# Two-layer transformer trunk: stick-breaking, latent and banded attention, gated feed-forward

A Trainium2 kernel in Tile, and a series of changes to it. Each change is traced through the code, then its result is given.

The kernel runs two mixers, each followed by a gated feed-forward, over 1024 tokens held as two halves of 512 columns. Operands are split into a rounded high part and a remainder, and `mm3` issues three matmuls into PSUM for each pair of operand tiles. In the feed-forward, `Seven` forms each 2 by 2 block product from seven block products, whose weight blocks `Pair` loads into four `wr` slots for `t` = 0 and four `vr` slots for `t` = 1, while `todo` interleaves the products of neighbouring blocks. Activations live in a heap of 60 slots under tag `u`, and PSUM is shared out by `bank`, `banks` and `out_bank`. Data dependences between tile accesses, together with the slot counts and the order of first writes within a tag, order the engines and the DMAs.

## The inputs

The reference program's inputs, by name, type and shape:

~~~text
x: float32 [1, 1024, 1024]
ev_w_in: float32 [1, 1024, 2208]
ev_g_cq: float32 [1, 384]
ev_w_uq: float32 [1, 384, 768]
ev_g_ckv: float32 [1, 256]
ev_w_ukv: float32 [1, 256, 1024]
ev_w_out: float32 [1, 1024, 1024]
od_w_qkv: float32 [1, 1024, 3072]
od_rel_bias: float32 [1, 16, 513]
od_w_out: float32 [1, 1024, 1024]
g_mix: float32 [2, 1024]
g_ffn: float32 [2, 1024]
w_gate: float32 [2, 1024, 2816]
w_up: float32 [2, 1024, 2816]
w_down: float32 [2, 2816, 1024]
g_final: float32 [1024]
~~~

## The kernel

This version passes the check below. Parts that the changes do not touch are left out, as marked.

~~~python
from contextlib import ExitStack, contextmanager
import numpy as np
import concourse.bass as bass
import concourse.tile as tile
from concourse import mybir
from concourse._compat import with_exitstack
F32 = mybir.dt.float32
F32R = mybir.dt.float32r
AF = mybir.ActivationFunctionType
ALU = mybir.AluOpType
AX = mybir.AxisListType
P = 128
S = 1024
D = 1024
KD = D // P
HALF = 512
FT = 22
GROUPS = [3, 3, 3, 2]
NEG = -(2.0 ** 100)
ZMAX = 88.0
MM_US = 0.216
HEAP = 60
LOADS = 4
AHEAD = 2
LAG = 2
G_MIX0, G_FFN0, G_MIX1, G_FFN1, G_FIN, G_CQ, G_CKV, G_N = 0, 8, 16, 24, 32, 40, 43, 45
MIX0_TEMPS = {"a": (4, 1024), "b": (3, 1024), "c": (4, 1024), "f": (3, 512)}
BAND_TEMPS = {"a": (3, 1024), "b": (2, 1024), "f": (2, 512), "bias": (3, 1280), "t": (2, 512), "y": (4, 512)}
FFN_TEMPS = {"vr": (4, 512), "vh": (4, 512), "vl": (4, 512), "s": (4, 512), "e": (9, 512)}
class Stream:
    def __init__(self):
        self.h = [[], []]
        self.u = [([], []), ([], [])]
        self.acc = [None, None]
        self.r = [None, None]
        self.rc = [None, None]
        self.ops = {x: [] for x in ("11", "21", "22", "t1", "t2", "t3", "t4")}
class Weight:
    def __init__(self, parts, per=HALF):
        self.parts, self.per = parts, per
    def at(self, c, n):
        hi, lo = self.parts[c // self.per]
        cs = slice(c % self.per, c % self.per + n)
        return hi[:, cs], lo[:, cs]
class Pair:
    def __init__(self, trunk, t, n, srcs):
        self.k, self.t, self.n = trunk, t, n
        self.srcs, self.raw = srcs, {}
    def load(self, *names):
        for x in names:
            self.raw[x] = self.k.wtile(self.t, "r", F32)
            self.k.nc.sync.dma_start(self.raw[x][:, :self.n], self.srcs[x])
    def sums(self):
        self.load("21", "22")
        tt, n, r = self.k.nc.vector.tensor_tensor, self.n, self.raw
        cut = lambda x: x[:, :n]
        r["s1"], r["s2"] = self.k.tmp("s"), self.k.tmp("s")
        tt(cut(r["s1"]), cut(r["21"]), cut(r["22"]), ALU.add)
        tt(cut(r["s2"]), cut(r["s1"]), cut(r["11"]), ALU.subtract)
        tt(cut(r["21"]), cut(r["11"]), cut(r["21"]), ALU.subtract)
        tt(cut(r["12"]), cut(r["12"]), cut(r["s2"]), ALU.subtract)
        r["s3"], r["s4"] = r["21"], r["12"]
    def operand(self, name):
        if name in ("11", "12"):
            self.load(name)
        k, n = self.k, self.n
        hi, lo = k.wtile(self.t, "h", F32R), k.wtile(self.t, "l", F32R)
        k.split(self.raw[name][:, :n], hi[:, :n], lo[:, :n])
        if name == "12":
            self.sums()
        return Weight([(hi, lo)])
class Seven:
    USES = {"1": ("11", "11"), "2": ("12", "21"), "6": ("s2", "t2"), "5": ("s1", "t1"), "7": ("s3", "t3"),
            "4": ("22", "t4"), "3": ("s4", "22")}
    def __init__(self, trunk, make, moving, put):
        self.k, self.make, self.moving, self.put = trunk, make, moving, put
        self.pairs = None
        self.y, self.z = [None, None], [None, None]
    def step(self, p, t):
        k = self.k
        if self.pairs is None:
            self.pairs = [self.make(i) for i in range(2)]
            self.x = k.banks()
        a, b = self.USES[p]
        w, xs = self.pairs[t].operand(a), self.moving(b)
        if p == "2":
            self.y[t] = k.out_bank()
        if p == "5":
            self.z[t] = k.bank()
        ps = self.y[t] if p == "2" else self.z[t] if p in "53" else self.x[:, t, :]
        for i, (xh, xl) in enumerate(xs):
            wh, wl = w.at(i * P, P)
            k.mm3(ps, wh, wl, xh, xl, p in "125" and i == 0, i == len(xs) - 1, p in "6743")
        self.put(p, t, ps)
    def run(self, products):
        for p in products:
            for t in range(2):
                self.step(p, t)
class Trunk:
    def __init__(self, ctx, tc, a):
        self.tc, self.nc, self.a = tc, tc.nc, a
        self.n = 0
        pool = lambda name, bufs, **k: ctx.enter_context(tc.tile_pool(name=name, bufs=bufs, **k))
        self.cp = pool("consts", 1)
        self.wp = pool("weights", 1)
        self.hp = pool("heap", HEAP)
        self.lp = pool("loads", LOADS)
        self.sp = pool("small", 4)
        self.ps = pool("psum", 1, space=bass.MemoryType.PSUM)
        self.dp = pool("spill", 1, space=bass.MemoryType.DRAM)
        self.pending = []
    def nm(self, s):
        self.n += 1
        return f"{s}{self.n}"
    @contextmanager
    def phase(self, name, temps):
        with self.tc.tile_pool(name=name, bufs=1) as self.tp:
            self.temps = temps
            yield
    def unit(self, dt=F32, shape=(P, HALF)):
        return self.hp.tile(list(shape), dt, tag="u", name=self.nm("u"))
    def load(self, src):
        t = self.lp.tile([P, HALF], F32, tag="ld", name=self.nm("ld"))
        self.nc.sync.dma_start(t, src)
        return t
    def tmp(self, role, dt=F32, shape=None):
        bufs, cols = self.temps[role]
        if shape is None:
            shape = (P, 2, HALF) if cols == 1024 else (P, cols)
        return self.tp.tile(list(shape), dt, tag=role, bufs=bufs, name=self.nm(role))
    def bank(self):
        return self.ps.tile([P, HALF], F32, tag="mm", bufs=2, name=self.nm("mm"))
    def banks(self):
        return self.ps.tile([P, 2, HALF], F32, tag="z", bufs=2, name=self.nm("z"))
    def out_bank(self):
        return self.ps.tile([P, HALF], F32, tag="o", bufs=2, name=self.nm("o"))
    def load_consts(self):
        nc, a, cp = self.nc, self.a, self.cp
        self.g = cp.tile([P, G_N], F32, name="gains")
        nc.sync.dma_start(self.g, a["gains"])
        self.eps = cp.tile([P, 1], F32, name="eps")
        nc.vector.memset(self.eps, 1e-6)
        self.ones = cp.tile([P, P], F32, name="ones")
        nc.vector.memset(self.ones, 1.0)
        self.ident = cp.tile([P, P], F32, name="ident")
        nc.gpsimd.affine_select(out=self.ident, in_=self.ones, pattern=[[1, P]], compare_op=ALU.is_equal,
                                fill=0.0, base=0, channel_multiplier=-1)
        raw = self.tmp("f")
        nc.gpsimd.affine_select(out=raw[:, 0:P], in_=self.ones, pattern=[[-1, P]], compare_op=ALU.is_ge,
                                fill=0.0, base=0, channel_multiplier=1)
        nc.vector.memset(raw[:, P:2 * P], 1.0)
        nc.vector.memset(raw[:, 2 * P:], 0.0)
        self.masks = cp.tile([P, HALF], F32R, name="masks")
        nc.vector.tensor_copy(self.masks, raw)
        self.tri, self.carry_ones = self.masks[:, 0:P], self.masks[:, P:2 * P]
        self.zeros = self.masks[:, 2 * P:3 * P]
        self.negblk = cp.tile([4, 4], F32, name="negblk")
        nc.vector.memset(self.negblk, -1.0)
        nc.gpsimd.affine_select(out=self.negblk, in_=self.negblk, pattern=[[1, 4]],
                                compare_op=ALU.is_equal, fill=0.0, base=0, channel_multiplier=-1)
    def eng(self, e):
        return self.nc.gpsimd if e[0] == "p" else self.nc.vector
    def round_to(self, eng, hi, src):
        if eng[0] == "a":
            self.nc.scalar.copy(hi, src)
        else:
            self.eng(eng).tensor_copy(hi, src)
    def rest(self, eng, lo, src, hi):
        self.eng(eng).tensor_tensor(lo, src, hi.bitcast(F32), ALU.subtract)
    def split(self, src, hi, lo, eng_hi="act", eng_lo="pool"):
        self.round_to(eng_hi, hi, src)
        self.rest(eng_lo, lo, src, hi)
    def wtile(self, t, part, dt):
        if t:
            return self.tmp("v" + part, dt)
        return self.wp.tile([P, HALF], dt, tag="w" + part, bufs=4, name=self.nm("w" + part))
    def weight(self, src, n=1024, eng_hi="act", eng_lo="pool", into=None):
        parts = []
        for c in range(0, n, HALF):
            w = min(HALF, n - c)
            raw = self.wtile(0, "r", F32)
            hi, lo = into[c // HALF] if into else (self.wtile(0, "h", F32R), self.wtile(0, "l", F32R))
            self.nc.sync.dma_start(raw[:, :w], src[:, c:c + w])
            self.split(raw[:, :w], hi[:, :w], lo[:, :w], eng_hi, eng_lo)
            parts.append((hi, lo))
        return Weight(parts)
    def mm3(self, out, wh, wl, xh, xl, first, last, onto=False):
        mm = self.nc.tensor.matmul
        mm(out, wh, xh, start=first, stop=False, skip_group_check=onto)
        mm(out, wh, xl, start=False, stop=False, skip_group_check=onto)
        mm(out, wl, xh, start=False, stop=last, skip_group_check=onto)
    def dense(self, out, w, x, ks, m=P):
        for i, k in enumerate(ks):
            self.mm3(out, *w.at(k * m, m), x[0][k], x[1][k], i == 0, i == len(ks) - 1)
            yield 3 * MM_US
    def now(self, gen):
        for _ in gen:
            pass
    def square_sum(self, acc, t, eng="dve"):
        n = t.shape[-1]
        if acc is None:
            acc = self.unit()[:, :n]
            self.nc.scalar.square(acc, t)
            return acc
        sq = self.unit()[:, :n]
        self.nc.scalar.square(sq, t)
        self.eng(eng).tensor_tensor(acc, acc, sq, ALU.add)
        return acc
    def use_exp_ln(self):
        self.tc.keep_in_program_order(self.nc.scalar.preload_act_table_set("natural_log_exp_and_others"))
    def rstd(self, acc, dim, ps=None):
        nc = self.nc
        n = acc.shape[-1]
        ps = (self.out_bank() if ps is None else ps)[:, :n]
        nc.tensor.matmul(ps, self.ones, acc, start=True, stop=True)
        v, l, r = (self.unit()[:, :n] for _ in range(3))
        nc.scalar.activation(l, ps, AF.Ln, bias=self.eps, scale=1.0 / dim)
        nc.vector.tensor_scalar(v, ps, -0.5 / dim, -0.5e-6, ALU.mult, ALU.add)
# ... lines 219 to 222 left out
        return r
    def feed(self, s, hf, t, gi, eng="dve"):
        g = self.g[:, gi:gi + 1]
        hi, lo = self.unit(F32R), self.unit(F32R)
        self.nc.scalar.activation(hi, t, AF.Identity, scale=g)
        self.nc.vector.scalar_tensor_tensor(lo, t, g, hi.bitcast(F32), ALU.mult, ALU.subtract)
        s.u[hf][0].append(hi)
        s.u[hf][1].append(lo)
        s.acc[hf] = self.square_sum(s.acc[hf], t, eng)
    def close(self, s, hf, dim=D, columns=False):
        ps = self.out_bank()
        s.r[hf] = self.rstd(s.acc[hf], dim, ps)
        if columns:
            self.columns(s, hf, ps)
    def columns(self, s, hf, ps):
        nc = self.nc
        for b in range(4):
            nc.tensor.matmul(ps[:, b:b + 1], s.r[hf][0:1, b * P:(b + 1) * P], self.ones[0:1, 0:1],
                             start=True, stop=True)
        s.rc[hf] = self.sp.tile([P, 4], F32, tag="rc", name=self.nm("rc"))
        nc.vector.tensor_copy(s.rc[hf], ps[:, 0:4])
    def halves(self, tiles):
        return [tuple(t[:, c:c + HALF] for t in tiles) for c in (0, HALF)]
    def start(self, vts, proj):
# ... lines 247 to 249 left out
        x0 = self.load(a["x"][0, 0])
        vw[0] = self.weight(a["w_vb"][0], eng_lo="dve")
        psv, psq, pss = [None, None], [None, None], [None, None]
        def token_values(hf, k):
            n = 8 * hf + k
            self.feed(s, hf, self.load(a["x"][hf, k]) if n else x0, G_MIX0 + k, "pool")
            if n < 2:
                qk[n] = self.weight(a["w_qkb"][n], eng_hi=("act", "dve")[n], eng_lo="dve",
                                    into=self.halves([self.tmp("a", F32R, (P, 1024)) for _ in range(2)]))
            if n == 3:
                vw[1] = self.weight(a["w_vb"][1], eng_hi="dve", eng_lo="dve")
            if k == 0:
                psv[hf] = self.banks()
# ... lines 263 to 267 left out
        def query_key(hf, k):
            if k == 0:
                psq[hf] = [self.bank(), self.bank()]
            for i in range(2):
                self.mm3(psq[hf][i], *qk[i].at(k * P, P), s.u[hf][0][k], s.u[hf][1][k], k == 0, k == KD - 1)
        def root(hf):
            pss[hf] = self.out_bank()
            s.r[hf] = self.rstd(s.acc[hf], D, pss[hf])
        def put(hf):
            for i in range(2):
                self.sb_put(i, psq[hf][i], s.r[hf], proj)
            self.columns(s, hf, pss[hf])
            for b in range(2):
                self.put_values(s, psv[hf][:, b, :], 4 * hf + 2 * b, 256, vts)
# ... lines 282 to 287 left out
    def spill(self, name):
        return [[self.dp.tile([P, HALF], F32, name=f"{name}{h}_{k}") for k in range(KD)] for h in range(2)]
    def out_loads(self, o_row, last, parts):
        for k in range(KD):
            if k != last:
                t, hi, lo = self.load(o_row[k]), self.unit(F32R), self.unit(F32R)
                self.split(t, hi, lo, "act", "pool" if k % 2 else "dve")
                parts[k] = hi, lo
                yield
    def out_half(self, hf, w, parts, resid, goff, ks, s, h_d):
        nc = self.nc
        o = [x[0] for x in parts], [x[1] for x in parts]
# ... lines 300 to 311 left out
        if hf == 0:
            self.blocks(s, hf, goff)
    def parted(self, t, eng="dve"):
        hi, lo = self.unit(F32R), self.unit(F32R)
        self.split(t, hi, lo, "act", eng)
        return hi, lo
# ... lines 318 to 339 left out
    def ffn(self, layer, s, goff, h_d, parts, hold, done):
# ... lines 341 to 345 left out
        spill = [{x: self.dp.tile([P, HALF], F32, name=f"f{layer}_{i}_{x}") for x in names(i)} for i in range(npair)]
        def hidden(i):
            gate = {}
            h = {}
            def make(t):
                w = a[("w_gate", "w_up")[t]][layer]
                return Pair(self, t, HALF, {x + y: w[2 * i + (x == "2"), :, (y == "2") * HALF:][:, :HALF]
                                            for x in "12" for y in "12"})
            def found(t, name, src, out):
                if t == 0:
                    nc.scalar.activation(out, src, AF.Silu)
                    gate[name] = out
                else:
                    eng = nc.vector if name == "21" else nc.gpsimd
                    eng.tensor_tensor(out, src, gate[name], ALU.mult)
                    h[name] = out
            kept = {}
            def put(p, t, ps):
                if p in "165":
                    c = kept[p, t] = self.lp.tile([P, HALF], F32, tag="ld", name=self.nm("ld")) if p == "1" else self.tmp("e")
                    nc.scalar.copy(c, ps)
                if p in "23":
                    c = kept["1" if p == "2" else "6", t]
                    tt(c, ps, c, ALU.add)
                    found(t, "11" if p == "2" else "12", c, c)
                if p == "7":
                    c = kept["5", t]
                    tt(c, ps, c, ALU.add)
                    found(t, "22", c, c)
                if p == "4":
                    found(t, "21", ps, self.tmp("e") if t == 0 else gate["21"])
                if p == "3" and t == 1:
                    if i < plain:
                        for x, (y, op, v) in {"t1": ("12", ALU.subtract, "11"), "t2": ("22", ALU.subtract, "t1"),
                                              "t3": ("22", ALU.subtract, "12"), "t4": ("21", ALU.subtract, "t2")}.items():
                            h[x] = self.tmp("e")
                            tt(h[x], h[y], h[v], op)
                    for x in names(i):
                        nc.sync.dma_start(spill[i][x], h[x])
            return Seven(self, make, lambda b: s.ops[b], put)
        hs = [[None] * KD, [None] * KD]
        def total(hf, m):
            if hs[hf][m] is None:
                hs[hf][m] = self.unit()
                nc.sync.dma_start(hs[hf][m], h_d[hf][m])
            return hs[hf][m]
        def part(i, x, eng="dve"):
            return self.parted(self.load(spill[i][x]), eng)
        def cols(i0, c):
            return 2 * i0 * P, c * P
        def down(i0, c, rnd, ops):
            c0, n = cols(i0, c)
            def make(t):
                m = 2 * (2 * rnd + t)
                return Pair(self, t, n, {x + y: a["w_down"][layer, m + (x == "2"), :, c0 + (y == "2") * n:][:, :n]
                                         for x in "12" for y in "12"})
            def moving(b):
                if b not in ops:
                    ops[b] = [part(i, b) for i in range(i0, i0 + c)]
                return ops[b]
            kept = {}
            def put(p, t, ps):
                m = 2 * (2 * rnd + t)
                add = lambda h, x, eng=nc.vector: eng.tensor_tensor(h, x, h, ALU.add)
                if p in "16":
                    kept[p, t] = self.tmp("e")
                    nc.scalar.copy(kept[p, t], ps)
                if p == "2":
                    add(total(0, m), ps)
                    add(total(0, m), kept["1", t], nc.gpsimd)
                if p == "5":
                    add(total(1, m + 1), ps)
                if p == "7":
                    add(total(1, m + 1), ps)
                if p == "4":
                    add(total(0, m + 1), ps)
                if p == "3":
                    add(total(1, m), ps)
                    add(total(1, m), kept["6", t], nc.gpsimd)
            return Seven(self, make, moving, put)
        todo = [hidden(i) for i in range(npair)]
        i0 = 0
        for c in GROUPS[:-1]:
            ops = {}
            todo += [down(i0, c, rnd, ops) for rnd in range(2)]
            i0 += c
        todo[0].step("1", 0)
        self.blocks(s, 1, goff)
        s.h = hs
        todo[0].step("1", 1)
        todo[0].run("2")
        todo[1].run("1")
        for n, sv in enumerate(todo):
            sv.run("657")
            if n < len(todo) - 1:
                todo[n + 1].run("12" if n else "2")
            sv.run("43")
        c = GROUPS[-1]
        c0, n = cols(i0, c)
        h1 = [[[], []], [[], []]]
        for hf in range(2):
            for x in range(2):
                for i in range(i0, i0 + c):
                    hi, lo = part(i, f"{x + 1}{hf + 1}")
                    h1[hf][0].append(hi)
                    h1[hf][1].append(lo)
        wsrc = lambda m: a["w_down"][layer, m, :, c0:c0 + 2 * c * P]
        def add(w, hf, m, cs=slice(0, HALF)):
            ps = self.bank()[:, 0:cs.stop - cs.start]
            x = [t[:, cs] for t in h1[hf][0]], [t[:, cs] for t in h1[hf][1]]
            self.now(self.dense(ps, w, x, range(2 * c)))
            tt(hs[hf][m][:, cs], ps, hs[hf][m][:, cs], ALU.add)
        self.use_exp_ln()
        held = []
        for n, (hf, cs) in enumerate(parts):
            for m in range(KD):
                while hold and len(held) < min(m + 3, KD):
                    held.append(self.weight(wsrc(len(held)), 2 * c * P, into=[(self.unit(F32R), self.unit(F32R))]))
                add(held[m] if hold else self.weight(wsrc(m), 2 * c * P), hf, m, cs)
                done(n, m)
    def step(self, *stages):
        keep = []
        for st in self.pending:
            st.pop(0)()
            if st:
                keep.append(st)
        stages[0]()
        if len(stages) > 1:
            keep.append(list(stages[1:]))
        self.pending = keep
    def flush(self):
        while self.pending:
            keep = []
            for st in self.pending:
                st.pop(0)()
                if st:
                    keep.append(st)
            self.pending = keep
# ... lines 484 to 494 left out
    def values(self, wsrc, s, kper, nk, ng, vts, hfs):
        nc = self.nc
        u = s.u
        ws = [self.weight(x, eng_lo="dve") for x in wsrc]
        ncol = ng * 256
        per = HALF // ncol
        for b0 in range(4 * hfs[0], 4 * hfs[-1] + 4, per):
            ps = self.bank()
            for b in range(per):
                hf, r = divmod(b0 + b, 4)
                ts = slice(r * P, (r + 1) * P)
                for k in range(nk):
                    wh, wl = ws[k // kper].at(k % kper * ncol, ncol)
                    self.mm3(ps[:, b * ncol:(b + 1) * ncol], u[hf][0][k][:, ts], u[hf][1][k][:, ts],
                             wh, wl, k == 0, k == nk - 1)
                    yield 3 * MM_US * ncol / HALF
            self.put_values(s, ps, b0, ncol, vts)
    def put_values(self, s, ps, b0, ncol, vts):
        for g in range(ncol // P):
            if b0 % 4 == 0:
                vts[g].append(self.unit(F32, (P, 4, P)))
            for b in range(b0, b0 + HALF // ncol):
                hf, r = divmod(b, 4)
                v, q = vts[g][hf][:, r, :], ps[:, (b - b0) * ncol + g * P:][:, :P]
                self.nc.scalar.activation(v, q, AF.Identity, scale=s.rc[hf][:, r:r + 1])
    def weighted(self, o, vt, j, w, cs, first, last):
        for e in range(2):
            rh = slice(64 * e, 64 * e + 64)
            self.nc.tensor.matmul(o[rh, cs], vt[j // 4][:, j % 4, rh], w[:, e, cs], start=first, stop=last)
    def sb_project(self, p, s, out):
        for i in range(2):
            w = self.weight(self.a["w_qkb"][2 * p + i], eng_hi="dve", eng_lo="dve")
            for hf in range(2):
                ps = self.bank()
                yield from self.dense(ps, w, s.u[hf], range(KD))
                self.sb_put(i, ps, s.r[hf], out)
    def sb_put(self, i, ps, r, out):
        nc = self.nc
        qq, kk, kl = out
        t = self.unit()
        nc.vector.scalar_tensor_tensor(t, ps, 1.0 if i else 0.125, r, ALU.mult, ALU.mult)
        x, y, l = (self.unit(F32R) for _ in range(3))
        self.split(t, x, l, "act", "dve")
        move = lambda dst, rd, src, rs: nc.sync.dma_start(dst[rd, :].bitcast(F32), src[rs, :].bitcast(F32))
        up, down = slice(0, 64), slice(64, 128)
        move(y, down, x, down)
        move(y, up, x if i else l, down)
        move(x, down, x if i else l, up)
        for e in range(2):
            (qq, kk)[i][e].append((x, y)[e])
        if i:
            kl.append(l)
    def sb_attend(self, p, proj, vt, o_d):
        for hf in range(2):
            st = {}
            for j in range(4 * hf + 3, -1, -1):
                self.sb_step(p, hf, j, proj, vt, st, o_d)
                yield 1.0 if j < 4 * hf else 1.0 - 0.244 * (j - 4 * hf)
    def sb_step(self, p, hf, j, proj, vt, st, o_d):
        nc = self.nc
        mm = nc.tensor.matmul
        qq, kk, kl = proj
        kh, r = divmod(j, 4)
        ks = slice(r * P, (r + 1) * P)
        diag = kh == hf
        top = j == 4 * hf + 3
        c0 = r * P if diag else 0
        cs = slice(c0, HALF)
        x = {}
        def causal(t):
            nc.gpsimd.affine_select(out=t, in_=t, pattern=[[0, 2], [1, P]], compare_op=ALU.is_gt,
                                    fill=0.0, base=0, channel_multiplier=-1)
        def scores():
            z = self.banks()
            for e in range(2):
                rh = slice(64 * e, 64 * e + 64)
                mm(z[:, e, cs], kk[e][kh][:, ks], qq[e][hf][:, cs], start=True, stop=False)
                mm(z[:, e, cs], kl[kh][rh, ks], qq[e][hf][rh, cs], start=False, stop=True)
            zc, t = self.tmp("a"), self.tmp("b")
            nc.vector.tensor_scalar(zc[:, :, cs], z[:, :, cs], ZMAX, None, ALU.min)
            nc.scalar.activation(t[:, :, cs], zc[:, :, cs], AF.Exp)
            nc.scalar.activation(t[:, :, cs], t[:, :, cs], AF.Ln, bias=1.0)
            nc.vector.tensor_tensor(t[:, :, cs], t[:, :, cs], zc[:, :, cs], ALU.max)
            if diag:
                causal(t[:, :, c0:c0 + P])
            sh, sl = self.tmp("c", F32R), self.tmp("c", F32R)
            nc.scalar.copy(sh[:, :, cs], t[:, :, cs])
            for e in range(2):
                self.rest(("dve", "pool")[e], sl[:, e, cs], t[:, e, cs], sh[:, e, cs])
            x.update(zc=zc, sh=sh, sl=sl)
        def weights():
            if top:
                st["carry"] = self.tmp("b", F32R)
                nc.gpsimd.memset(st["carry"].bitcast(F32), 0.0)
            carry = st["carry"]
            b = self.banks()
            for e in range(2):
                mm(b[:, e, cs], self.tri, x["sh"][:, e, cs], start=True, stop=False)
            if not top:
                for e in range(2):
                    mm(b[:, e, cs], self.carry_ones[0:33, :], carry[0:33, e, cs], start=False, stop=False)
            for e in range(2):
                mm(b[:, e, cs], self.tri, x["sl"][:, e, cs], start=False, stop=True)
            if j > 0:
                nc.scalar.copy(carry[0:1, :, cs], b[0:1, :, cs])
                nc.vector.tensor_tensor(carry[32:33, :, cs], b[0:1, :, cs], carry[0:1, :, cs].bitcast(F32),
                                        ALU.subtract)
            w = x["zc"]
            nc.vector.tensor_tensor(w[:, :, cs], w[:, :, cs], b[:, :, cs], ALU.subtract)
            nc.scalar.activation(w[:, :, cs], w[:, :, cs], AF.Exp)
            if diag:
                causal(w[:, :, c0:c0 + P])
        def outputs():
            if top:
                st["o"] = self.out_bank()
                mm(st["o"], self.zeros, self.masks, start=True, stop=False)
            self.weighted(st["o"], vt, j, x["zc"], cs, False, j == 0)
            if j == 0:
                ot = self.tmp("f")
                nc.scalar.copy(ot, st["o"])
                nc.sync.dma_start(o_d[hf][4 + p], ot)
        idle = [lambda: None] * (LAG - 1)
        self.step(scores, *idle, weights, *idle, outputs)
    def mla_latent(self, tiles, s, raw):
        nc, a = self.nc, self.a
        for i in tiles:
            w = self.weight(a["w_c"][i], eng_lo="dve")
            for hf in range(2):
                ps = self.bank()
                yield from self.dense(ps, w, s.u[hf], range(KD))
                t = self.unit()
                nc.vector.tensor_tensor(t, ps, s.r[hf], ALU.mult)
                raw[i // 3][hf].append(t)
    def mla_norm(self, g, raw, s):
        for hf in range(2):
            for k, t in enumerate(raw[g][hf]):
                self.feed(s, hf, t, (G_CQ, G_CKV)[g] + k)
                yield
            self.close(s, hf, (384, 256)[g], g == 1)
            yield
    def rope_key(self, s):
        nc, a = self.nc, self.a
        self.cs, self.kc = [], []
        w = self.weight(a["w_c"][5], eng_lo="dve")
        for hf in range(2):
            cs = self.unit()
            nc.sync.dma_start(cs, a["rope"][hf])
            self.cs.append(cs)
            ps = self.bank()
            yield from self.dense(ps, w, s.u[hf], range(KD))
            c, t, b = self.unit(), self.unit(), self.unit()
            nc.gpsimd.tensor_tensor(c[64:128, :], cs[64:128, :], s.r[hf][64:128, :], ALU.mult)
            self.rope(t, b, ps, c, 64)
            kc = self.unit()
            nc.sync.dma_start(kc[32:64, :], a["qc"])
            nc.sync.dma_start(kc[96:128, :], a["kc"])
# ... lines 651 to 653 left out
    def rope(self, t, b, ps, cs, lo):
        nc = self.nc
        nc.vector.tensor_tensor(t[lo:96, :], ps[lo:96, :], cs[lo:96, :], ALU.mult)
        nc.vector.tensor_tensor(b[64:96, :], ps[96:128, :], cs[96:128, :], ALU.mult)
        nc.vector.tensor_tensor(t[64:96, :], t[64:96, :], b[64:96, :], ALU.add)
    def mla_keys(self, p, s, out, role, hfs):
        nc, a = self.nc, self.a
        w = self.weight(a["w_uk"][p], 256)
        for hf in hfs:
            ps = self.bank()
            yield from self.dense(ps, w, s.u[hf], range(2))
            for e in range(2):
                rh = slice(64 * e, 64 * e + 64)
                hi, lo = self.unit(F32R), self.unit(F32R)
                t = self.tmp(role, F32, (P, HALF))
# ... lines 669 to 685 left out
    def mla_project(self, p, cq, ckv, out, role="c", hfs=(0, 1)):
        yield from self.mla_keys(p, ckv, out[1], role, hfs)
        for e in range(2):
            yield from self.mla_query(2 * p + e, cq, out[0][e], role, hfs)
    def neg_max_rows(self, m2, nh, dsts):
        nc = self.nc
        m = self.sp.tile([P, 2, 4], F32, tag="m", name=self.nm("m"))
# ... lines 693 to 700 left out
    def mla_max(self, hf, proj):
        nc = self.nc
        qs, ks = proj
        m2 = self.sp.tile([P, 2, 4, 2], F32, tag="m2", name=self.nm("m2"))
# ... lines 705 to 715 left out
        yield
    def soft_step(self, lag, scores, cs, st, vt, j, first, last, dest):
        x = {}
        def front():
# ... lines 720 to 733 left out
        def back():
            if first:
                st["o"] = self.out_bank()
            self.weighted(st["o"], vt, j, x["ex"], cs, first, last)
            if last:
                self.soft_finish(st["o"], st["esum"], *dest)
        self.step(front, *[lambda: None] * (lag - 1), back)
    def soft_finish(self, o, esum, row, k, keep):
# ... lines 742 to 751 left out
        if keep:
            hi, lo = self.unit(F32R), self.unit(F32R)
            self.split(ot, hi, lo, "dve", "dve")
            row[k] = (hi, lo)
        else:
            nc.sync.dma_start(row[k], ot)
    def mla_attend(self, p, hf, proj, vt, o_d):
        nc = self.nc
        mm = nc.tensor.matmul
        qs, ks = proj
        st = {}
        nj = 4 * hf + 4
        for j in range(nj):
            kh, r = divmod(j, 4)
            bs = slice(r * P, (r + 1) * P)
            diag = kh == hf
            cs = slice(r * P if diag else 0, HALF)
            kr = 104 if diag else 100
            def scores(ex, kh=kh, bs=bs, cs=cs, kr=kr):
                z = self.banks()
                for e in range(2):
                    qh, ql = qs[e][hf]
                    kth, ktl = ks[e][kh]
                    mm(z[:, e, cs], kth[0:kr, bs], qh[0:kr, cs], start=True, stop=False)
                    mm(z[:, e, cs], kth[0:96, bs], ql[0:96, cs], start=False, stop=False)
                    mm(z[:, e, cs], ktl[0:96, bs], qh[0:96, cs], start=False, stop=True)
                nc.scalar.activation(ex[:, :, cs], z[:, :, cs], AF.Exp, scale=96 ** -0.5)
            self.soft_step(2 * LAG, scores, cs, st, vt, j, j == 0, j == nj - 1, (o_d[hf], p, p == 3))
            yield 1.0 if not diag else 1.0 - 0.25 * r
    def band_project(self, p, s, out, hfs=(0, 1)):
        nc, a = self.nc, self.a
        for i in range(2):
            w = self.weight(a["w_qk1"][2 * p + i], eng_hi="dve", eng_lo="dve" if p == 0 else "pool")
            for hf in hfs:
                ps = self.bank()
# ... lines 787 to 789 left out
                for e in range(2):
                    x, y = self.unit(F32R), self.tmp("y", F32R) if i and e == 0 else self.unit(F32R)
                    rh = slice(64 * e, 64 * e + 64)
                    rl = slice(64 - 64 * e, 128 - 64 * e)
                    self.split(t[rh, :], x[rh, :], (x[rl, :], y[0:64, :])[i == 0], "act", "dve")
                    if i == 0:
                        nc.sync.dma_start(x[rl, :].bitcast(F32), x[rh, :].bitcast(F32))
                    else:
                        nc.scalar.copy(y[0:64, :], t[rh, :])
                        nc.gpsimd.memset(y[64:68, :].bitcast(F32), 1.0)
                    out[i][e].append((x, y))
    def band_bias(self, p, name):
        nc, a = self.nc, self.a
        t = self.tmp("bias", F32, (P, 2, 640))
        for e in range(2):
            nc.sync.dma_start(t[:, e, :], a[name][2 * p + e])
        nc.gpsimd.memset(t[64:128, :, 0:64], NEG)
        nc.gpsimd.memset(t[0:64, :, 576:640], NEG)
        return t
    def band_max(self, hf, proj, tq):
        nc = self.nc
        qs, ks = proj
        m2 = self.sp.tile([P, 2, 4, 2], F32, tag="m2", name=self.nm("m2"))
        for r in range(4):
            i = 4 * hf + r
            for kh in range(hf + 1):
                b0 = max(i - 4, 4 * kh)
                b1 = min(i, 4 * kh + 3)
                n = (b1 - b0 + 1) * P
                k0 = (b0 - 4 * kh) * P
                y0 = (b0 - i + 4) * P
                z = self.banks()
                for e in range(2):
                    rh = slice(64 * e, 64 * e + 64)
                    nc.tensor.matmul(z[:, e, :n], qs[e][hf][0][rh, r * P:(r + 1) * P], ks[e][kh][0][rh, k0:k0 + n],
                                     start=True, stop=True)
                for e in range(2):
                    nc.vector.tensor_tensor_reduce(out=z[:, e, :n], in0=z[:, e, :n], in1=tq[:, e, y0:y0 + n],
                                                   op0=ALU.add, op1=ALU.max, scale=1.0, scalar=-3.0e38,
                                                   accum_out=m2[:, e, r, kh:kh + 1])
            yield
        self.neg_max_rows(m2, hf + 1, [qs[e][hf][1][64:68, :] for e in range(2)])
        yield
    def band_attend(self, p, hf, proj, tk, vt, o_d):
        nc = self.nc
        mm = nc.tensor.matmul
        qs, ks = proj
        st = {}
        order = [0, 1, 2, 3] if hf == 0 else [3, 4, 5, 6, 7, 2, 1, 0]
        for n, j in enumerate(order):
            kh, r = divmod(j, 4)
            bs = slice(r * P, (r + 1) * P)
            i0, i1 = max(j, 4 * hf), min(j + 4, 4 * hf + 3)
            cs = slice((i0 - 4 * hf) * P, (i1 - 4 * hf + 1) * P)
            xs = slice((i0 - j) * P, (i1 - j + 1) * P)
            def scores(ex, kh=kh, bs=bs, cs=cs, xs=xs):
                z = self.banks()
                for e in range(2):
                    mm(z[:, e, cs], ks[e][kh][0][:, bs], qs[e][hf][0][:, cs], start=True, stop=False)
                    mm(z[:, e, cs], ks[e][kh][1][0:68, bs], qs[e][hf][1][0:68, cs], start=False, stop=True)
                nc.vector.tensor_tensor(ex[:, :, cs], z[:, :, cs], tk[:, :, xs], ALU.add)
                nc.scalar.activation(ex[:, :, cs], ex[:, :, cs], AF.Exp)
            self.soft_step(LAG, scores, cs, st, vt, j, n == 0, n == len(order) - 1, (o_d[hf], p, p == 7))
            yield 1.0 - 0.25 * (3 - i1 + i0)
    def with_max(self, steps, maxes, skip, every=1):
        for n, w in enumerate(steps):
            if n >= skip and (n - skip) % every == 0:
                next(maxes, None)
            yield w
        for _ in maxes:
            pass
    def chain(self, *gens):
        for g in gens:
            yield from g
    def free(self, gen):
        for _ in gen:
            yield 0.0
    def ending(self, gen):
        yield from gen
        self.flush()
    def mixer0(self, h_d):
        nc, a = self.nc, self.a
        o_d = self.spill("o0_")
        out = Stream()
        ks = [4, 5, 6, 7, 0, 1, 2, 3]
        half = lambda hf: self.out_half(hf, a["w_out0"], o_p[hf], lambda hf, m: a["x"][hf, m], G_FFN0, ks, out, h_d)
        with self.phase("mix0", MIX0_TEMPS):
            self.load_consts()
# ... lines 878 to 885 left out
            def prepare():
                yield from self.mla_latent([0, 1, 2], u, raw)
                yield from self.with_max(self.mla_latent([3, 4], u, raw), self.mla_norm(0, raw, cq), 0, 4)
                for hf in range(2):
                    nc.vector.tensor_tensor(self.cs[hf], self.cs[hf], cq.r[hf], ALU.mult)
                queries = self.chain(*[self.mla_query(e, cq, mla[0][e], "f", (0, 1)) for e in range(2)])
                yield from self.with_max(queries, self.mla_norm(1, raw, ckv), 2, 2)
                yield from self.values([a["w_uv"][0]], ckv, 2, 2, 2, va, [0, 1])
                yield from self.mla_keys(0, ckv, mla[1], "f", (0, 1))
                yield from self.free(self.mla_max(0, mla))
# ... lines 896 to 929 left out
    def mixer1(self, u, h_d, h2_d):
# ... lines 931 to 952 left out
                def late(p=p, nxt=nxt):
                    nonlocal tqn, tkn
                    tqn, tkn = self.band_bias(p + 1, "bias_q"), self.band_bias(p + 1, "bias_k")
                    yield from self.band_max(0, nxt, tqn)
# ... lines 957 to 972 left out
        return out
    def run(self):
        nc, a = self.nc, self.a
        self.use_exp_ln()
        h_d, h1_d, h2_d = (self.spill(f"h{i}_") for i in range(3))
        s = self.mixer0(h_d)
        nxt = Stream()
        def to_mixer1(hf, m):
            h = s.h[hf][m]
            self.feed(nxt, hf, h, G_MIX1 + m)
            nc.sync.dma_start(h1_d[hf][m], h)
            if m == KD - 1:
                self.close(nxt, hf, columns=True)
        with self.phase("ffn0", FFN_TEMPS):
            self.ffn(0, s, G_FFN0, h_d, [(hf, slice(0, HALF)) for hf in range(2)], False, to_mixer1)
        s = self.mixer1(nxt, h1_d, h2_d)
        parts = [(0, slice(0, HALF)), (1, slice(0, HALF // 2)), (1, slice(HALF // 2, HALF))]
        acc = [None] * len(parts)
        def finish(n):
            hf, cs = parts[n]
            r = self.rstd(acc[n], D)
            per = HALF // (cs.stop - cs.start)
            for k0 in range(0, KD, per):
                y = self.unit()
                for k in range(k0, k0 + per):
                    h = s.h[hf][k][:, cs]
                    eng = nc.vector if n == 2 and k % 3 != 1 else nc.gpsimd
                    eng.tensor_tensor(y[:, (k - k0) * (HALF // per):][:, :HALF // per], h, r, ALU.mult)
                nc.sync.dma_start(a["y"][hf, k0:k0 + per, :, cs].rearrange("k p c -> p k c"),
                                  y.rearrange("p (k c) -> p k c", k=per))
        def to_out(n, m):
            hf, cs = parts[n]
            h = s.h[hf][m][:, cs]
            acc[n] = self.square_sum(acc[n], h)
            nc.scalar.activation(h, h, AF.Identity, scale=self.g[:, G_FIN + m:G_FIN + m + 1])
            if n and m == 0:
                finish(n - 1)
            if n == len(parts) - 1 and m == KD - 1:
                finish(n)
        with self.phase("ffn1", FFN_TEMPS):
            self.ffn(1, s, G_FFN1, h2_d, parts, True, to_out)
@with_exitstack
def tile_trunk(ctx: ExitStack, tc: tile.TileContext, a):
    Trunk(ctx, tc, a).run()
def _ktiles(w, cols):
    w = w[:, cols]
    kt = w.shape[0] // P
    return np.ascontiguousarray(w.reshape(kt, P, w.shape[1]).transpose(1, 0, 2)).reshape(P, -1)
def _mtiles(w, m=P):
    return np.stack([_ktiles(w, np.arange(i, i + m)) for i in range(0, w.shape[1], m)])
# ... lines 1023 to 1089 left out
def kernel(**inputs):
# ... lines 1091 to 1096 left out
    for name, arr in arrays.items():
        feed[f"in_{name}"] = arr
        args[name] = nc.dram_tensor(f"in_{name}", arr.shape, mybir.dt.from_np(arr.dtype), kind="ExternalInput").ap()
    args["y"] = nc.dram_tensor("out_y", (2, KD, P, HALF), F32, kind="ExternalOutput").ap()
# ... lines 1101 to 1106 left out
~~~

## The check

Each version is built for the chip and then run in the instruction-level simulator with its race detector on. The run must end, and the outputs must be finite and agree with the reference within bounds. A version can fail by a data race (a PSUM bank conflict among them), a semaphore race, a deadlock, NaN or inf, wrong values, a read of memory that it has not written, or a refusal by the build. The simulator fills memory that was never written with NaN and refuses most reads of bytes that still belong to an earlier tile. Tile gives a tile its slot at its first write; tiles of one tag take their slots in the order in which the code first writes them, while other ready work may be reordered; a deadlock over slots is found when the kernel is built.

## Change 1, to the kernel above

~~~diff
--- before.py
+++ after.py
@@ -434,11 +434,11 @@
         s.h = hs
         todo[0].step("1", 1)
         todo[0].run("2")
-        todo[1].run("1")
+        todo[1].run("12")
         for n, sv in enumerate(todo):
             sv.run("657")
-            if n < len(todo) - 1:
-                todo[n + 1].run("12" if n else "2")
+            if 1 <= n < len(todo) - 1:
+                todo[n + 1].run("12")
             sv.run("43")
         c = GROUPS[-1]
         c0, n = cols(i0, c)
~~~

The change moves product `2` of `todo[1]` ahead of products `6`, `5` and `7` of `todo[0]`. Two things are to be checked: whether `out_bank()` gives `todo[1]` banks that `todo[0]` no longer needs, and whether the raw tiles of `todo[1]` get slots of `wr` and `vr` without waiting for reads by `todo[0]` that the code's order of first writes places later.

Tag `o` has `bufs=2`, and product `2` of `todo[0]` takes both as `self.y[0]` and `self.y[1]`. No other product writes `y`, and `put` reads it once in `tt(c, ps, c, ALU.add)`. After that read `todo[1]` can have the banks, so the first place holds.

For `t` = 0 the order in `wr` is now `11`, `12`, `21`, `22` of `todo[0]`, then `11`, `12` of `todo[1]`. `sums()` ends the life of the first `11`, and the `11` of `todo[1]` takes its slot. The next `12` finds four holders. `21` is read as `s3` in product `7`, `22` in product `4`, `12` as `s4` in product `3`, and the `11` of `todo[1]` in its own `sums()`, whose loads come after this `12`.

Each of those three reads is a `split` that writes a new `wh` tile. Tag `wh` must first receive the high part of the `12` of `todo[1]`, and that needs the raw `12`. The raw tile waits for the splits and the splits wait for the raw tile. `vr` and `vh` do the same for `t` = 1, so the build cannot place the tiles.

Verdict: it deadlocks.

Result: the version deadlocked.

~~~text
DeadlockException: Deadlock detected!
Tile wr1401_6349 (needed by I-6350, InstDMACopy from kernel.py::52) is waiting for a slot of tag 'wr' of pool 'weights' (bufs=4); all of that tag's slots are held by wr1376_6246, wr1379_6252, wr1380_6254, wr1393_6309.
Tile vr1409_6380 (needed by I-6381, InstDMACopy from kernel.py::52) is waiting for a slot of tag 'vr' of pool 'ffn0' (bufs=4); all of that tag's slots are held by vr1384_6277, vr1387_6283, vr1388_6285, vr1397_6329.
If the tiles on a line above must be live at the same time, raise bufs= for their tag or give some of them another tag.
  line 1101, in kernel: with tile.TileContext(nc) as tc:
~~~

## Change 2, to the kernel above

This one passes the check and is taken as given; a later change starts from it.

~~~diff
--- before.py
+++ after.py
@@ -534,9 +534,16 @@
         t = self.unit()
         nc.vector.scalar_tensor_tensor(t, ps, 1.0 if i else 0.125, r, ALU.mult, ALU.mult)
         x, y, l = (self.unit(F32R) for _ in range(3))
-        self.split(t, x, l, "act", "dve")
         move = lambda dst, rd, src, rs: nc.sync.dma_start(dst[rd, :].bitcast(F32), src[rs, :].bitcast(F32))
         up, down = slice(0, 64), slice(64, 128)
+        if i:
+            l = [l, self.unit(F32R)]
+            self.round_to("act", x, t)
+            for e, (rows, rest) in enumerate(((up, down), (down, up))):
+                self.rest("dve", l[e][rows, :], t[rows, :], x[rows, :])
+                nc.gpsimd.memset(l[e][rest, :].bitcast(F32), 0.0)
+        else:
+            self.split(t, x, l, "act", "dve")
         move(y, down, x, down)
         move(y, up, x if i else l, down)
         move(x, down, x if i else l, up)
@@ -567,9 +574,8 @@
         def scores():
             z = self.banks()
             for e in range(2):
-                rh = slice(64 * e, 64 * e + 64)
                 mm(z[:, e, cs], kk[e][kh][:, ks], qq[e][hf][:, cs], start=True, stop=False)
-                mm(z[:, e, cs], kl[kh][rh, ks], qq[e][hf][rh, cs], start=False, stop=True)
+                mm(z[:, e, cs], kl[kh][e][:, ks], qq[e][hf][:, cs], start=False, stop=True)
             zc, t = self.tmp("a"), self.tmp("b")
             nc.vector.tensor_scalar(zc[:, :, cs], z[:, :, cs], ZMAX, None, ALU.min)
             nc.scalar.activation(t[:, :, cs], zc[:, :, cs], AF.Exp)
@@ -592,7 +598,7 @@
                 mm(b[:, e, cs], self.tri, x["sh"][:, e, cs], start=True, stop=False)
             if not top:
                 for e in range(2):
-                    mm(b[:, e, cs], self.carry_ones[0:33, :], carry[0:33, e, cs], start=False, stop=False)
+                    mm(b[:, e, cs], self.carry_ones, carry[:, e, cs], start=False, stop=False)
             for e in range(2):
                 mm(b[:, e, cs], self.tri, x["sl"][:, e, cs], start=False, stop=True)
             if j > 0:
@@ -820,8 +826,7 @@
                 y0 = (b0 - i + 4) * P
                 z = self.banks()
                 for e in range(2):
-                    rh = slice(64 * e, 64 * e + 64)
-                    nc.tensor.matmul(z[:, e, :n], qs[e][hf][0][rh, r * P:(r + 1) * P], ks[e][kh][0][rh, k0:k0 + n],
+                    nc.tensor.matmul(z[:, e, :n], qs[e][hf][0][:, r * P:(r + 1) * P], ks[e][kh][0][:, k0:k0 + n],
                                      start=True, stop=True)
                 for e in range(2):
                     nc.vector.tensor_tensor_reduce(out=z[:, e, :n], in0=z[:, e, :n], in1=tq[:, e, y0:y0 + n],
~~~

## Change 3, on top of change 2

~~~diff
--- before.py
+++ after.py
@@ -598,7 +598,7 @@
                 mm(b[:, e, cs], self.tri, x["sh"][:, e, cs], start=True, stop=False)
             if not top:
                 for e in range(2):
-                    mm(b[:, e, cs], self.carry_ones, carry[:, e, cs], start=False, stop=False)
+                    mm(b[:, e, cs], self.carry_ones[0:33, :], carry[0:33, e, cs], start=False, stop=False)
             for e in range(2):
                 mm(b[:, e, cs], self.tri, x["sl"][:, e, cs], start=False, stop=True)
             if j > 0:
@@ -826,7 +826,8 @@
                 y0 = (b0 - i + 4) * P
                 z = self.banks()
                 for e in range(2):
-                    nc.tensor.matmul(z[:, e, :n], qs[e][hf][0][:, r * P:(r + 1) * P], ks[e][kh][0][:, k0:k0 + n],
+                    rh = slice(64 * e, 64 * e + 64)
+                    nc.tensor.matmul(z[:, e, :n], qs[e][hf][0][rh, r * P:(r + 1) * P], ks[e][kh][0][rh, k0:k0 + n],
                                      start=True, stop=True)
                 for e in range(2):
                     nc.vector.tensor_tensor_reduce(out=z[:, e, :n], in0=z[:, e, :n], in1=tq[:, e, y0:y0 + n],
~~~

The change returns the carry matmul to partitions 0 to 32 and the `band_max` matmul to each head's 64 partitions, keeping the padded `kl` tiles. Two things are to be checked: whether every nonzero row of `carry` lies within `carry[0:33]`, and whether `rh` selects matching high parts of `qs` and `ks` that give `m2` a maximum good enough for the softmax shift.

When `top` holds, `nc.gpsimd.memset(st["carry"].bitcast(F32), 0.0)` clears all 128 rows of `carry`. Afterwards only `carry[0:1, :, cs]` and `carry[32:33, :, cs]` are written. The slice `0:33` covers rows 0 to 32, so it includes both; the 95 rows left out hold zeros. `self.carry_ones[0:33, :]` names the same 33 partitions and still has 128 columns, so the sum added to `b` is unchanged.

In `band_project`, `split` puts the high part of head `e` into `x[rh, :]` for `i` = 0 and for `i` = 1, with the `rh` that `band_max` rebuilds. The matmul therefore pairs high part with high part. What leaves `m2` is the product of the query's high part with the key's rounding remainder in `x[rl, :]`, which is small beside the products of the high parts. The shift enters through rows 64 to 67 of `qs[e][hf][1]` against ones in `ks`, so all keys of a query receive the same one. It scales that query's exponentials by one factor, and the largest exponent stays near zero. The diff creates no tile and leaves every `kl` line alone.

Verdict: it passes the check.

Result: the version passed the check.

## Change 4, to the kernel above

~~~diff
--- before.py
+++ after.py
@@ -61,13 +61,13 @@
         tt(cut(r["12"]), cut(r["12"]), cut(r["s2"]), ALU.subtract)
         r["s3"], r["s4"] = r["21"], r["12"]
     def operand(self, name):
+        if name == "s2":
+            self.sums()
         if name in ("11", "12"):
             self.load(name)
         k, n = self.k, self.n
         hi, lo = k.wtile(self.t, "h", F32R), k.wtile(self.t, "l", F32R)
         k.split(self.raw[name][:, :n], hi[:, :n], lo[:, :n])
-        if name == "12":
-            self.sums()
         return Weight([(hi, lo)])
 class Seven:
     USES = {"1": ("11", "11"), "2": ("12", "21"), "6": ("s2", "t2"), "5": ("s1", "t1"), "7": ("s3", "t3"),
@@ -88,9 +88,10 @@
         if p == "5":
             self.z[t] = k.bank()
         ps = self.y[t] if p == "2" else self.z[t] if p in "53" else self.x[:, t, :]
+        first, final = p in "125", p in "243"
         for i, (xh, xl) in enumerate(xs):
             wh, wl = w.at(i * P, P)
-            k.mm3(ps, wh, wl, xh, xl, p in "125" and i == 0, i == len(xs) - 1, p in "6743")
+            k.mm3(ps, wh, wl, xh, xl, first and i == 0, final and i == len(xs) - 1)
         self.put(p, t, ps)
     def run(self, products):
         for p in products:
~~~

The change delays `sums()` until operand `s2` and keeps each PSUM accumulation group open until its last product, without `skip_group_check`. Two things are to be checked: whether `put` may read `self.x` and `self.z` between products of an open group, and whether `wr` and `vr` have slots for `21` and `22` of `todo[0]` after `todo[1]` has loaded its `11`.

Products `1`, `6`, `7`, `4` write `self.x[:, t, :]`, products `5`, `3` write `self.z[t]`, and `2` writes `self.y[t]`. Each is 512 F32 values, one bank, so no two groups share a bank. Starts stay at `1`, `2`, `5`; stops move to `4`, `3`, `2`. The Trainium skill's PSUM page says that the stop flag has no observable effect and that a synchronised read inside an open group is allowed, so on the chip `put` may read there.

For `t` = 0 the order in `wr` is now `11`, `12` of `todo[0]`, `11` of `todo[1]`, then `21`, `22` of `todo[0]` from `sums()` at product `6`. Nothing has freed a slot: the first `11` is still to be read in `sums()`, `12` is held until `s4`, and the other `11` until the `sums()` of `todo[1]`. `21` takes slot four and `22` is the fifth tile.

`s1` needs `22`. `s2` needs `s1`, and `11`, `12` and `21` are held until those results exist. The loads of `todo[1]` that would free its `11` stand behind `22`. `vr` has four slots and the same five tiles, so both tags lock.

Verdict: it deadlocks.

Result: the version deadlocked.

~~~text
DeadlockException: Deadlock detected!
Tile vr1401_6359 (needed by I-6360, InstDMACopy from kernel.py::52) is waiting for a slot of tag 'vr' of pool 'ffn0' (bufs=4); all of that tag's slots are held by vr1372_6226, vr1380_6267, vr1389_6309, vr1400_6357.
Tile wr1394_6331 (needed by I-6332, InstDMACopy from kernel.py::52) is waiting for a slot of tag 'wr' of pool 'weights' (bufs=4); all of that tag's slots are held by wr1324_6091, wr1376_6246, wr1385_6289, wr1393_6329.
If the tiles on a line above must be live at the same time, raise bufs= for their tag or give some of them another tag.
  line 1102, in kernel: with tile.TileContext(nc) as tc:
~~~

## Change 5, to the kernel above

~~~diff
--- before.py
+++ after.py
@@ -26,7 +26,7 @@
 G_MIX0, G_FFN0, G_MIX1, G_FFN1, G_FIN, G_CQ, G_CKV, G_N = 0, 8, 16, 24, 32, 40, 43, 45
 MIX0_TEMPS = {"a": (4, 1024), "b": (3, 1024), "c": (4, 1024), "f": (3, 512)}
 BAND_TEMPS = {"a": (3, 1024), "b": (2, 1024), "f": (2, 512), "bias": (3, 1280), "t": (2, 512), "y": (4, 512)}
-FFN_TEMPS = {"vr": (4, 512), "vh": (4, 512), "vl": (4, 512), "s": (4, 512), "e": (9, 512)}
+FFN_TEMPS = {"vr": (5, 512), "vh": (4, 512), "vl": (4, 512), "s": (4, 512), "e": (9, 512)}
 class Stream:
     def __init__(self):
         self.h = [[], []]
@@ -61,13 +61,13 @@
         tt(cut(r["12"]), cut(r["12"]), cut(r["s2"]), ALU.subtract)
         r["s3"], r["s4"] = r["21"], r["12"]
     def operand(self, name):
+        if name == "s2":
+            self.sums()
         if name in ("11", "12"):
             self.load(name)
         k, n = self.k, self.n
         hi, lo = k.wtile(self.t, "h", F32R), k.wtile(self.t, "l", F32R)
         k.split(self.raw[name][:, :n], hi[:, :n], lo[:, :n])
-        if name == "12":
-            self.sums()
         return Weight([(hi, lo)])
 class Seven:
     USES = {"1": ("11", "11"), "2": ("12", "21"), "6": ("s2", "t2"), "5": ("s1", "t1"), "7": ("s3", "t3"),
@@ -88,9 +88,10 @@
         if p == "5":
             self.z[t] = k.bank()
         ps = self.y[t] if p == "2" else self.z[t] if p in "53" else self.x[:, t, :]
+        first, final = p in "125", p in "243"
         for i, (xh, xl) in enumerate(xs):
             wh, wl = w.at(i * P, P)
-            k.mm3(ps, wh, wl, xh, xl, p in "125" and i == 0, i == len(xs) - 1, p in "6743")
+            k.mm3(ps, wh, wl, xh, xl, first and i == 0, final and i == len(xs) - 1)
         self.put(p, t, ps)
     def run(self, products):
         for p in products:
@@ -184,11 +185,11 @@
             self.split(raw[:, :w], hi[:, :w], lo[:, :w], eng_hi, eng_lo)
             parts.append((hi, lo))
         return Weight(parts)
-    def mm3(self, out, wh, wl, xh, xl, first, last, onto=False):
+    def mm3(self, out, wh, wl, xh, xl, first, last):
         mm = self.nc.tensor.matmul
-        mm(out, wh, xh, start=first, stop=False, skip_group_check=onto)
-        mm(out, wh, xl, start=False, stop=False, skip_group_check=onto)
-        mm(out, wl, xh, start=False, stop=last, skip_group_check=onto)
+        mm(out, wh, xh, start=first, stop=False)
+        mm(out, wh, xl, start=False, stop=False)
+        mm(out, wl, xh, start=False, stop=last)
     def dense(self, out, w, x, ks, m=P):
         for i, k in enumerate(ks):
             self.mm3(out, *w.at(k * m, m), x[0][k], x[1][k], i == 0, i == len(ks) - 1)
~~~

The change delays `sums()` until operand `s2`, adds a fifth `vr` slot, keeps PSUM groups open across products and removes `onto` from `mm3`. Two things are to be checked: whether `wr` and `vr` each hold every raw tile live when `sums()` loads `21` and `22`, and whether the groups in `self.x` and `self.z` accumulate correctly across the reads in `put`.

`FFN_TEMPS` now gives `vr` five slots, but `wtile` still passes `bufs=4` for `wr`. For `t` = 0 the order in `wr` is `11`, `12` of `todo[0]`, `11` of `todo[1]`, then `21`, `22` of `todo[0]` when product `6` calls `sums()`. The first four fill the tag. `22` waits, `s1` needs `22`, and `s2` needs `s1`. The first `11` and `12` are held for `s2`, and `21` for `s1`. The `11` of `todo[1]` waits for loads that stand behind `22`. That circle is closed.

For `t` = 1 all five `vr` tiles get slots, yet its `s1` follows the `s1` and `s2` of `t` = 0 in the order of tag `s`, and those are never written. The five tiles stay held, and the `12` of `todo[1]` finds no `vr` slot either. The build ends in a deadlock.

The groups are not what stops the build. Starts stay at products `1`, `2`, `5`, each group has its own bank, and the Trainium skill's PSUM page permits a synchronised read of a partial sum on the chip. `dense` never passed `onto`, so its start and stop flags are unchanged.

Verdict: it deadlocks.

Result: the version deadlocked.

~~~text
DeadlockException: Deadlock detected!
Tile vr1423_6480 (needed by I-6481, InstDMACopy from kernel.py::52) is waiting for a slot of tag 'vr' of pool 'ffn0' (bufs=5); all of that tag's slots are held by vr1372_6226, vr1380_6267, vr1389_6309, vr1400_6357, vr1401_6359.
Tile wr1394_6331 (needed by I-6332, InstDMACopy from kernel.py::52) is waiting for a slot of tag 'wr' of pool 'weights' (bufs=4); all of that tag's slots are held by wr1324_6091, wr1376_6246, wr1385_6289, wr1393_6329.
If the tiles on a line above must be live at the same time, raise bufs= for their tag or give some of them another tag.
  line 1102, in kernel: with tile.TileContext(nc) as tc:
~~~

## Change 6, to the kernel above

~~~diff
--- before.py
+++ after.py
@@ -592,7 +592,7 @@
                 mm(b[:, e, cs], self.tri, x["sh"][:, e, cs], start=True, stop=False)
             if not top:
                 for e in range(2):
-                    mm(b[:, e, cs], self.carry_ones[0:33, :], carry[0:33, e, cs], start=False, stop=False)
+                    mm(b[:, e, cs], self.carry_ones, carry[:, e, cs], start=False, stop=False)
             for e in range(2):
                 mm(b[:, e, cs], self.tri, x["sl"][:, e, cs], start=False, stop=True)
             if j > 0:
@@ -820,8 +820,7 @@
                 y0 = (b0 - i + 4) * P
                 z = self.banks()
                 for e in range(2):
-                    rh = slice(64 * e, 64 * e + 64)
-                    nc.tensor.matmul(z[:, e, :n], qs[e][hf][0][rh, r * P:(r + 1) * P], ks[e][kh][0][rh, k0:k0 + n],
+                    nc.tensor.matmul(z[:, e, :n], qs[e][hf][0][:, r * P:(r + 1) * P], ks[e][kh][0][:, k0:k0 + n],
                                      start=True, stop=True)
                 for e in range(2):
                     nc.vector.tensor_tensor_reduce(out=z[:, e, :n], in0=z[:, e, :n], in1=tq[:, e, y0:y0 + n],
~~~

The change widens the carry matmul in `weights` and the maximum matmul in `band_max` to all 128 partitions. Two things are to be checked: whether every row of `carry` outside rows 0 and 32 is written and zero when it is read, and whether the other 64 rows of `qs[e][hf][0]` and `ks[e][kh][0]` are written and contribute only terms that `m2` may contain.

`st["carry"]` is a tile of 128 rows, and at `top` `nc.gpsimd.memset(st["carry"].bitcast(F32), 0.0)` writes all of it before any `carry` matmul. Later writes touch only `carry[0:1, :, cs]` and `carry[32:33, :, cs]`, so 126 rows stay zero. `self.carry_ones` is `self.masks[:, P:2 * P]`, copied from a region that was set to 1.0 in all 128 rows. Rows 33 to 127 therefore add 95 products of one and zero, and `b` keeps its value.

In `band_project` a query tile gets its high part in `x[rh, :]`, and `nc.sync.dma_start` copies it to `x[rl, :]`. A key tile gets its high part in `x[rh, :]` and its remainder in `x[rl, :]`, both from `split`. All 128 rows of both are thus written, and the dependences on `x` place the matmul after those writes.

The 64 added rows contribute the query's high part times the key's remainder. The first matmul of `scores` in `band_attend` contracts the same two tiles over the same 128 rows, so this term belongs to the score and brings `m2` nearer to the true maximum.

Verdict: it passes the check.

Result: the version passed the check.
